# A change to a kernel

A Trainium2 kernel in raw Bass. Each change is traced through the code before it is run; then its result is given, and at the end why.

## The inputs

From the reference program:

~~~python
D_MODEL = 1024
BATCH = 1
SEQ = 1024
DEPTH = 1
MEM_LEN = 256
NORM_EPS = 1e-6
MLA_HEADS = 8
MLA_NOPE_DIM = 64
MLA_ROPE_DIM = 32
MLA_QK_DIM = MLA_NOPE_DIM + MLA_ROPE_DIM
MLA_V_DIM = 64
MLA_Q_RANK = 192
MLA_KV_RANK = 128
ROPE_BASE = 10000.0
Q_BLOCK = 128
HG_HEADS = 4
HG_KEY_DIM = 128
HG_VAL_DIM = 128
HG_CHUNK = 64
MLA_WIDTH = MLA_HEADS * MLA_V_DIM
HG_FWIDTH = HG_HEADS * HG_KEY_DIM
HG_WIDTH = HG_HEADS * HG_VAL_DIM
MIX_WIDTH = MLA_WIDTH + HG_WIDTH
IN_SIZES = (MLA_Q_RANK, MLA_KV_RANK, MLA_ROPE_DIM, HG_FWIDTH, HG_FWIDTH, HG_FWIDTH, HG_WIDTH, HG_WIDTH)
IN_WIDTH = sum(IN_SIZES)
X_HEADS = 4
X_HEAD_DIM = D_MODEL // X_HEADS
MOE_GROUPS = 8
MOE_PER_GROUP = 8
MOE_EXPERTS = MOE_GROUPS * MOE_PER_GROUP
MOE_TOP_K = 2
MOE_HIDDEN = 256
MOE_BLOCK = 128
_first_inputs = first_inputs
SSM_GROUP = 16
SSM_WIDTH = D_MODEL // 2
SSM_GROUPS = SSM_WIDTH // SSM_GROUP
SSM_STATE = 64
CONV_WIDTH = D_MODEL
CONV_K = 3
D_FF = 4 * D_MODEL
DT_MIN = 1e-3
DT_MAX = 1e-1
def setup_inputs(seed=0):
    out = dict(first_inputs(seed))
    for name, value in second_inputs(seed + 1).items():
        if name != "x":
            out[name + "_2"] = value
    return out
def setup_inputs(seed=0):
    import zlib
    import numpy as np
    out = dict(_drawn_inputs(seed))
    spreads = {}
    factors = {'norm_ffn': 8.0,
     'moe_w_group': 3.831,
     'moe_b_group': 8.0,
     'moe_w_expert': 4.103,
     'moe_b_expert': 8.0,
     'moe_w_gate': 3.809,
     'moe_w_up': 3.583,
     'moe_w_down': 3.585,
     'norm_mix_g_2': 59.373,
     'b_in_2': 59.419,
     'lam_re_2': 64.0,
     'lam_im_2': 64.0,
     'log_dt_2': 64.0,
     'ssm_b_re_2': 64.0,
     'ssm_b_im_2': 64.0,
     'ssm_c_re_2': 64.0,
     'ssm_c_im_2': 64.0,
     'ssm_d_2': 200.0,
     'w_glu_a_2': 3.276,
     'w_glu_b_2': 23.905,
     'conv_b_2': 200.0,
     'norm_mlp_g_2': 200.0,
     'norm_final_g_2': 22.885}
    for name, (base, spread) in spreads.items():
        noise = np.random.default_rng([zlib.crc32(name.encode()), seed]).standard_normal(out[name].shape)
        drawn = base * np.exp(spread * noise) if base else spread * noise
        out[name] = jnp.asarray(drawn.astype(out[name].dtype))
    for name, factor in factors.items():
        out[name] = (out[name] * factor).astype(out[name].dtype)
    return out
~~~

## The kernel

This version passes the check below. Parts that the changes do not touch are left out, as marked.

~~~python
import math
from contextlib import ExitStack
import numpy as np
import concourse.bass as bass
from concourse import mybir
P = 128
F32 = mybir.dt.float32
F32R = mybir.dt.float32r
BF16 = mybir.dt.bfloat16
I32 = mybir.dt.int32
ALU = mybir.AluOpType
ACT = mybir.ActivationFunctionType
AX = mybir.AxisListType.X
T = 1024
NT = T // P
D = 1024
KD = D // P
EPS = 1e-6
CH = 512
MH, NOPE, ROPE, VD = 8, 64, 32, 64
# ... lines 21 to 27 left out
MEM = 256
XH, XD = 4, 256
G, PG, E, EH = 8, 8, 64, 256
# ... lines 31 to 53 left out
        self.nc, self.ctx, self.n, self.live, self.spent = nc, ctx, 0, [], []
# ... lines 55 to 76 left out
def sbuf(ctx, nc, name, shape, dt=F32):
# ... lines 78 to 80 left out
    return tensor, nc.alloc_sbuf_tensor_at(other, shape, F32, offset=nc.sbuf_base - 4 * math.prod(shape[1:]))
def psum(ctx, nc, name, banks):
    return ctx.enter_context(nc.psum_tensor(name, [P, banks, CH], F32))
# ... lines 84 to 120 left out
def norm_transpose(c, name, src, dst, gain, tiles, keep=None):
    nc = c.nc
    c.recycle()
    with ExitStack() as ctx:
# ... lines 125 to 129 left out
        squared, scale_ready, row_ready, turned, evacuated = [
            c.sem(f"{name}_{x}") for x in ("squared", "scale_ready", "row_ready", "turned", "evacuated")]
        kept = [c.sem(f"{name}_kept{b}") for b in range(2)]
        with nc.Block() as block:
            @block.scalar
            def _(act):
# ... lines 136 to 139 left out
                nc.scalar.activation(junk[:, 0:1], ssq[:, 0:1], ACT.Copy).then_inc(squared, 1)
# ... lines 141 to 178 left out
def norm_split(c, name, src, dst, gain, tiles, room=None, loads=(), arrived=None, fetch=None,
# ... lines 180 to 187 left out
    with ExitStack() as ctx:
# ... lines 189 to 194 left out
        summed, rooted, inverted, row_ready, turned, high_ready, evacuated = [c.sem(f"{name}_{x}") for x in (
            "summed", "rooted", "inverted", "row_ready", "turned", "high_ready", "evacuated")]
# ... lines 197 to 201 left out
        with nc.Block() as block:
# ... lines 203 to 223 left out
            def _(act):
# ... lines 225 to 240 left out
                for m in range(tiles):
                    act.wait_ge(turned, m + 1)
                    nc.scalar.activation(part(m, 0).bitcast(F32R), sums(m), ACT.Copy).then_inc(high_ready, 1)
# ... lines 244 to 299 left out
    def __init__(self, w, rows, src, evacuate, engine, tokens=None, then=None, finish=None, after=0,
                 ready=None):
        self.w, self.rows, self.evacuate, self.engine, self.then = w, rows, evacuate, engine, then
        self.src, self.nk, self.finish, self.after, self.ready = src, w.shape[1], finish, after, ready
        self.tokens = tokens or (lambda b: slice(b * P, (b + 1) * P))
class Stream:
    def __init__(self, c, ctx, name, kp=2, cuts=2):
# ... lines 307 to 319 left out
    def first_high(self, act, jobs, ready):
        raw, (high, _) = self.first_pieces(self.pieces(jobs)[0][2])
        act.wait_ge(self.c.arrived[0], 16 * (self.c.arrivals[0] + 1))
        self.c.nc.scalar.activation(high.bitcast(F32R), raw, ACT.Copy).then_inc(ready, 1)
    def first_low(self, dve, jobs, ready, done):
        raw, (high, low) = self.first_pieces(self.pieces(jobs)[0][2])
        dve.wait_ge(ready, 1)
        self.c.nc.vector.tensor_tensor(low.bitcast(F32R), raw, high, ALU.subtract).then_inc(done, 1)
def project(c, name, stream, jobs, banks=8, source=None, side=None, following=None, fetch=None):
# ... lines 329 to 331 left out
    n, started, before, precut = len(pieces), stream.started, list(c.arrivals), stream.precut
# ... lines 333 to 336 left out
    with ExitStack() as ctx:
# ... lines 338 to 352 left out
        def make_high(act, s):
# ... lines 354 to 356 left out
            nc.scalar.activation(part(s, 0).bitcast(F32R), raw(s), ACT.Copy).then_inc(high_ready, 1)
# ... lines 358 to 361 left out
        def cut_source(eng, m):
            at = (slice(None), slice(None), slice(m * P, (m + 1) * P))
            high, low = [t[at] for t in jobs[0].src]
            if eng == "scalar":
                nc.scalar.activation(high.bitcast(F32R), source[at], ACT.Copy).then_inc(source_high, 1)
            else:
                nc.vector.wait_ge(source_high, m + 1)
                nc.vector.tensor_tensor(low.bitcast(F32R), source[at], high, ALU.subtract).then_inc(source_low, 1)
# ... lines 370 to 403 left out
        with nc.Block() as block:
# ... lines 405 to 428 left out
            def _(pe):
                for s, (i, first, _) in enumerate(pieces):
                    job = jobs[i]
                    high, low = [t.bitcast(F32R) for t in job.src]
# ... lines 433 to 468 left out
def turn_split(c, name, items, parts):
    nc = c.nc
    c.recycle()
    with ExitStack() as ctx:
        ps = psum(ctx, nc, f"{name}_ps", 8)
        turned, high_ready, emptied = [c.sem(f"{name}_{x}") for x in ("turned", "high_ready", "emptied")]
        sums = lambda n: ps[:, n % 8].rearrange("p (k t) -> p k t", t=P)
        with nc.Block() as block:
# ... lines 477 to 485 left out
            def _(act):
                for n in range(len(items)):
                    act.wait_ge(turned, n + 1)
                    nc.scalar.activation(parts(n)[0].bitcast(F32R), sums(n), ACT.Copy).then_inc(high_ready, 1)
            @block.vector
            def _(dve):
                for n in range(len(items)):
                    dve.wait_ge(high_ready, n + 1)
                    high, low = parts(n)
                    nc.vector.tensor_tensor(low.bitcast(F32R), sums(n), high, ALU.subtract).then_inc(emptied, 1)
def turn(c, name, items, evacuate):
    nc = c.nc
    c.recycle()
    with ExitStack() as ctx:
        ps = psum(ctx, nc, f"{name}_ps", 8)
        turned = c.sem(f"{name}_turned")
        out = [c.sem(f"{name}_out{e}") for e in range(2)]
# ... lines 503 to 522 left out
def attention(c, name, heads, keys, qT, kT, v, out, scale, width):
# ... lines 524 to 529 left out
    with ExitStack() as ctx:
        ps_s = [psum(ctx, nc, f"{name}_scores{b}", nsb) for b in range(2)]
        ps_t = psum(ctx, nc, f"{name}_probsT", nsb)
        ps_o = psum(ctx, nc, f"{name}_out", 2)
        probs = sbuf(ctx, nc, f"{name}_probs", [P, 2, keys])
        probsT = sbuf(ctx, nc, f"{name}_probsT_sb", [P, 2, nk, P])
        top = sbuf(ctx, nc, f"{name}_top", [P, n])
        bias = sbuf(ctx, nc, f"{name}_bias", [P, n])
        total = sbuf(ctx, nc, f"{name}_total", [P, n])
        inv = sbuf(ctx, nc, f"{name}_inv", [P, n])
        scored, bias_ready, probs_ready, turned, mixed, stored = [
            c.sem(f"{name}_{x}") for x in
            ("scored", "bias_ready", "probs_ready", "turned", "mixed", "stored")]
        copied = [c.sem(f"{name}_copied{s}") for s in range(nsb)]
        per = min(nk, 4)
        def copy_bank(eng, copy, i, s):
# ... lines 546 to 548 left out
            copy(probsT[:, i % 2, per * s:per * (s + 1)].rearrange("p j q -> p (j q)"),
                 ps_t[:, s, :per * P]).then_inc(copied[s], 1)
        with nc.Block() as block:
            @block.tensor
            def _(pe):
# ... lines 554 to 563 left out
                def turn_probs(i):
                    pe.wait_ge(probs_ready, i + 1)
                    for s in range(nsb):
                        if i >= 1:
                            pe.wait_ge(copied[s], i)
                        for j in range(per):
                            ins = nc.tensor.transpose(ps_t[:, s, j * P:(j + 1) * P],
                                                      probs[:, i % 2, (per * s + j) * P:(per * s + j + 1) * P],
                                                      c.ident[:])
                        ins.then_inc(turned, 1)
                def mix(i):
                    h, m = divmod(i, NT)
                    for done in copied:
                        pe.wait_ge(done, i + 1)
                    if i >= 2:
                        pe.wait_ge(stored, i - 1)
                    for j in range(nk):
                        ins = nc.tensor.matmul(ps_o[:, i % 2, :width], probsT[:, i % 2, j, :], v(h, j),
                                               start=(j == 0), stop=(j == nk - 1))
                    ins.then_inc(mixed, 1)
# ... lines 584 to 591 left out
            def _(dve):
# ... lines 593 to 598 left out
                def finish(i):
# ... lines 600 to 603 left out
                    nc.vector.tensor_scalar(out(h, m), ps_o[:, i % 2, :width], inv[:, i:i + 1], None,
                                            ALU.mult).then_inc(stored, 1)
# ... lines 606 to 626 left out
def head_pairs(c, name, qT, kT, v, room, mixT, rq):
    nc = c.nc
    c.recycle()
    n, nsb, per = MH * NT, T // CH, CH // P
# ... lines 631 to 635 left out
    with ExitStack() as ctx:
        ps_s = [psum(ctx, nc, f"{name}_scores{b}", nsb) for b in range(2)]
        ps_t = psum(ctx, nc, f"{name}_probsT", nsb)
        ps_o = psum(ctx, nc, f"{name}_out", 2)
        probs = sbuf(ctx, nc, f"{name}_probs", [P, 2, T])
        probsT = [room, sbuf(ctx, nc, f"{name}_probsT_sb", [P, NT, 2, CH])[:]]
        top, bias, total, inv = [sbuf(ctx, nc, f"{name}_{x}", [P, n]) for x in ("top", "bias", "total", "inv")]
        scored, bias_ready, probs_ready, scaled, turned, mixed, stored = [
            c.sem(f"{name}_{x}") for x in
            ("scored", "bias_ready", "probs_ready", "scaled", "turned", "mixed", "stored")]
        copied = [c.sem(f"{name}_copied{s}") for s in range(nsb)]
        def copy_bank(eng, copy, i, s):
# ... lines 648 to 651 left out
            copy(probsT[g % 2][:, per * s:per * (s + 1), e // per, (e % per) * P:(e % per + 1) * P],
                 ps_t[:, s].rearrange("p (j q) -> p j q", q=P)).then_inc(copied[s], 1)
        with nc.Block() as block:
            @block.tensor
            def _(pe):
# ... lines 657 to 664 left out
                def mix(g, j):
                    if j == 0:
                        for s in range(nsb):
                            pe.wait_ge(copied[s], group * (g + 1))
                        if g >= 2:
                            pe.wait_ge(stored, g - 1)
                    for e in range(2):
                        ins = nc.tensor.matmul(ps_o[e * VD:(e + 1) * VD, g % 2], v[:, j, 2 * (g // nsb) + e],
                                               probsT[g % 2][:, j, e], start=(j == 0), stop=(j == NT - 1))
                    if j == NT - 1:
                        ins.then_inc(mixed, 1)
                def turn_probs(i):
                    pe.wait_ge(scaled, i + 1)
                    for s in range(nsb):
                        if i >= 1:
                            pe.wait_ge(copied[s], i)
                        for j in range(per):
                            ins = nc.tensor.transpose(ps_t[:, s, j * P:(j + 1) * P],
                                                      probs[:, i % 2, (per * s + j) * P:(per * s + j + 1) * P],
                                                      c.ident[:])
                        ins.then_inc(turned, 1)
# ... lines 686 to 714 left out
            def _(act):
# ... lines 716 to 723 left out
                def store(g):
                    act.wait_ge(mixed, g + 1)
                    nc.scalar.activation(mixT[:, g // nsb, (g % nsb) * CH:(g % nsb + 1) * CH], ps_o[:, g % 2],
                                         ACT.Copy).then_inc(stored, 1)
# ... lines 728 to 736 left out
def group_norm(c, name, x, sq, ssq, width, gain):
# ... lines 738 to 741 left out
    with nc.Block() as block:
# ... lines 743 to 753 left out
        def _(act):
            act.wait_ge(meaned, 1)
            nc.scalar.activation(ssq, ssq, ACT.Sqrt, bias=c.eps[:, 0:1], scale=1.0 / width).then_inc(rooted, 1)
def wide_norm(c, name, x, junk, ssq, width, gain, store=None):
# ... lines 758 to 761 left out
    with nc.Block() as block:
        @block.scalar
        def _(act):
# ... lines 765 to 769 left out
            nc.scalar.activation(ssq, ssq, ACT.Sqrt, bias=c.eps[:, 0:1], scale=1.0 / width).then_inc(rooted, 1)
# ... lines 771 to 781 left out
        if store:
            @block.sync
            def _(sp):
                out, stored = store
                for m in range(tiles):
                    sp.wait_ge(scaled, m + 1)
                    sp.dma_start(out[:, m], x[:, m, 0]).then_inc(stored, 16)
                sp.wait_ge(stored, 16 * tiles)
# ... lines 790 to 814 left out
def hgrn(c, inputs, q, keep, key, values, queries, out, lies):
# ... lines 816 to 819 left out
    with ExitStack() as ctx:
# ... lines 821 to 830 left out
        merged, turned, copied, update, stepped, summed, evacuated = [per_slot(n) for n in (
# ... lines 832 to 853 left out
        with nc.Block() as block:
# ... lines 855 to 862 left out
            def _(act):
                def step(a, r, h, i):
                    if i < LEVELS:
# ... lines 866 to 869 left out
                        nc.scalar.activation(mine[:, a].rearrange("p (n two w) -> p n two w", two=2, w=w // 2),
                                             operand(key[:, :, h], i), ACT.Copy).then_inc(gathered[a], 1)
# ... lines 872 to 879 left out
                    elif i == LEVELS + 1:
                        act.wait_ge(update[1 - a], 2 * (r + a))
                        for d in range(2):
                            act.wait_ge(turned[a], 2 * r + d + 1)
                            nc.scalar.activation(kdT[:, d], wide(a, d), ACT.Copy).then_inc(copied[a], 1)
                    elif i == LEVELS + 3:
                        act.wait_ge(summed[a], r + 1)
                        nc.scalar.activation(out[:, :, h * HK:(h + 1) * HK], wide(a, 0),
                                             ACT.Copy).then_inc(evacuated[a], 1)
# ... lines 889 to 951 left out
            def _(pe):
                def step(a, r, h, i):
# ... lines 954 to 983 left out
                    elif i == LEVELS + 2:
                        for d in range(2):
                            pe.wait_ge(copied[a], 2 * r + d + 1)
# ... lines 987 to 1020 left out
class RopeTables(Side):
# ... lines 1022 to 1044 left out
    def scalar_steps(self, act):
# ... lines 1046 to 1074 left out
        for d in range(2):
# ... lines 1076 to 1078 left out
            for h in range(HH):
                nc.scalar.activation(self.keep[:, d, h], self.keep[:, d, h], ACT.Identity,
                                     bias=self.lb[:, d, h:h + 1], scale=self.lb1[:, d, h:h + 1])
# ... lines 1082 to 1121 left out
def mla_prepare(c, a, mla_in, side, qn, gains, onorm, values, gate, hT, scratch, qT, kT, v, rq):
# ... lines 1123 to 1125 left out
    at = [0]
# ... lines 1127 to 1136 left out
    ring = [("low", 0)]
# ... lines 1138 to 1142 left out
    with ExitStack() as ctx:
# ... lines 1144 to 1147 left out
        ps_q, ps_kv, ps_t = psum(ctx, nc, "prep_q", 2), psum(ctx, nc, "prep_kv", 2), psum(ctx, nc, "prep_t", 4)
        turned, w_in, q_made, kv_made, tables_made = [c.sem(f"prep_{n}") for n in (
            "turned", "weights_in", "q_made", "kv_made", "tables_made")]
# ... lines 1151 to 1159 left out
        def bank(item, eng=None):
# ... lines 1161 to 1167 left out
        with nc.Block() as block:
# ... lines 1169 to 1174 left out
            def _(pe):
# ... lines 1176 to 1182 left out
                def low(m):
# ... lines 1184 to 1219 left out
            def _(act):
# ... lines 1221 to 1231 left out
                for i in range(NT + 1):
                    if i < NT:
                        kv = ps_kv[:].rearrange("p b (h d) -> p (b h) d", d=NOPE + VD)
# ... lines 1235 to 1246 left out
                        nc.scalar.activation(v[:, i], kv[:, :, NOPE:], ACT.Copy,
                                             scale=side.rstd[:, 1, i:i + 1]).then_inc(v_taken, 1)
                        act.wait_ge(k_summed, i + 1)
                        nc.scalar.activation(rk[:, i], rk[:, i], ACT.Sqrt, bias=side.under[:, i:i + 1],
# ... lines 1251 to 1255 left out
                    if i:
                        for j in range(2):
                            ps, sem = bank(("q", i - 1, j), act)
                            nc.scalar.activation(qT[:, 4 * j:4 * j + 4, (i - 1) * P:i * P],
                                                 ps[:QK].rearrange("p (h t) -> p h t", t=P),
                                                 ACT.Copy).then_inc(sem, 1)
                    if i < NT:
                        act.wait_ge(q_summed, i + 1)
                        nc.scalar.activation(rq[:, :, i], rq[:, :, i], ACT.Sqrt, bias=c.eps[:, 0:1],
# ... lines 1265 to 1268 left out
                        nc.scalar.activation(hT[:, HH:, i * P:(i + 1) * P],
                                             ps.rearrange("p (h t) -> p h t", t=P), ACT.Copy).then_inc(sem, 1)
# ... lines 1271 to 1273 left out
            def _(dve):
                do = c.chain("vector", dve)
                wide = lambda t, n: t.unsqueeze(2).to_broadcast([P, MH, n])
                def take_low(m):
                    ps, sem = bank(("low", m), dve)
# ... lines 1279 to 1299 left out
                for i in range(NT + 1):
                    if i < NT:
# ... lines 1302 to 1308 left out
                        kv = ps_kv[:].rearrange("p b (h d) -> p (b h) d", d=NOPE + VD)
# ... lines 1310 to 1312 left out
                        nc.vector.tensor_tensor(k[i % 2][:, :, 0:NOPE], kv[:, :, 0:NOPE], wide(factor[:, i], NOPE),
# ... lines 1314 to 1356 left out
def mix_first(c, a, x):
    nc = c.nc
    with ExitStack() as ctx:
        s = lambda n, shape, dt=F32: sbuf(ctx, nc, n, shape, dt)
        hT, high = twins(ctx, nc, "mix_hT", "mix_high", [P, KD, T])
# ... lines 1362 to 1369 left out
        lies = lambda n, shape, kb: nc.alloc_sbuf_tensor_at(n, shape, F32, offset=home + 1024 * kb)
        with ExitStack() as hg:
# ... lines 1372 to 1396 left out
            low = lies("mix_low", [P, KD, T], 48)
            pair = (high, low)
            jobs = [Job(w_in[:, :, 0:o], True, pair,
                        lambda b, ps: nc.scalar.activation(mla_in[:, b], ps[:, :o], ACT.Copy), "scalar")]
# ... lines 1401 to 1403 left out
            with low_:
# ... lines 1405 to 1429 left out
                norm_split(c, "mix", x, pair, gain, NT, room[:, :3 * D], fetch=fetch, stream=stream, following=jobs,
# ... lines 1431 to 1441 left out
        with ExitStack() as w_:
            pair = [sbuf(w_, nc, f"mix_out_{n}", [P, KD, T]) for n in ("high", "low")]
# ... lines 1444 to 1454 left out
        at = slice(i * CH, (i + 1) * CH)
        def evacuate(b, ps):
            if back and i == b == 0:
                nc.vector.wait_ge(*back)
            return nc.vector.tensor_tensor(x[:, b, at], ps, x[:, b, at], ALU.add)
        return evacuate
    return [Job(columns(w, i), True, src, add(i), "vector") for i in range(D // CH)]
class MemoryRows:
    TOP = 16 * 1024
    def __init__(self, c, a):
        nc = c.nc
        self.a, self.c = a, c
        at = nc.sbuf_top - self.TOP
# ... lines 1468 to 1474 stand in the diff
        for t, src in ((self.mem[:], a["mem"][0].rearrange("(m p) d -> p m d", p=P)),
                       (self.gains[:, 0], a["norm_mem"].to_broadcast([P, D])),
                       (self.gains[:, 1], a["norm_cross"].to_broadcast([P, D]))):
            sp.dma_start(t, src).then_inc(self.fetched, 16)
class RowsNorm(Side):
    banks = 6
    def __init__(self, c, x, dst, gain, room, ssq, rstd):
        self.c, self.x, self.dst, self.gain, self.ssq, self.rstd = c, x, dst, gain, ssq, rstd
        self.junk, self.normed = room[:, 2 * D:3 * D], room[:, 0:2 * D].rearrange("p (b d) -> p b d", b=2)
        self.summed, self.rooted, self.inverted, self.row_ready, self.turned, self.high_ready, self.split = [
            c.hold_sem(f"x_rows_{n}") for n in (
                "summed", "rooted", "inverted", "row_ready", "turned", "high_ready", "split")]
# ... lines 1487 to 1492 left out
    def scalar(self, act, s):
        nc = self.c.nc
        for m in self.due(s, 1):
            act.wait_ge(self.turned, m + 1)
            nc.scalar.activation(self.part(m, 0).bitcast(F32R), self.sums(m), ACT.Copy).then_inc(self.high_ready, 1)
        for m in self.due(s, -1):
# ... lines 1499 to 1501 left out
            nc.scalar.activation(self.rstd[:, m:m + 1], self.ssq[:, m:m + 1], ACT.Sqrt, bias=self.c.eps[:, 0:1],
                                 scale=1.0 / D).then_inc(self.rooted, 1)
    def vector(self, dve, s):
# ... lines 1505 to 1513 left out
        for m in self.due(s, 1):
            dve.wait_ge(self.high_ready, m + 1)
            nc.vector.tensor_tensor(self.part(m, 1).bitcast(F32R), self.sums(m), self.part(m, 0),
                                    ALU.subtract).then_inc(self.split, 1)
    def tensor(self, pe, s):
        nc = self.c.nc
        for m in self.due(s, 0):
            pe.wait_ge(self.row_ready, m + 1)
            if m >= 3:
                pe.wait_ge(self.split, m - 2)
            for k in range(KD):
                ins = nc.tensor.transpose(self.sums(m)[:, k], self.normed[:, m % 2, k * P:(k + 1) * P], self.c.ident[:])
            ins.then_inc(self.turned, 1)
class KeyNorm(Side):
    def __init__(self, c, kv, q, ssq, q_ssq, squares, junk, gain, other):
        self.c, self.kv, self.q, self.ssq, self.q_ssq, self.gain, self.other = c, kv, q, ssq, q_ssq, gain, other
# ... lines 1530 to 1532 left out
    def keys(self, m):
        return self.kv[:, m, 0:XH * XD].rearrange("p (h d) -> p h d", d=XD)
# ... lines 1535 to 1542 left out
    def vector_steps(self, dve):
# ... lines 1544 to 1546 left out
        for m in range(MEM // P):
# ... lines 1548 to 1554 left out
        for m in range(MEM // P):
# ... lines 1556 to 1558 left out
    def scalar_steps(self, act):
# ... lines 1560 to 1562 left out
        act.wait_ge(self.summed, MEM // P)
        nc.scalar.activation(self.ssq, self.ssq, ACT.Sqrt, bias=self.c.eps[:, 0:1],
# ... lines 1565 to 1575 left out
                if NT * h + m:
                    act.wait_ge(self.q_summed, NT * h + m)
                yield 0.65
def memory_attention(c, name, q, kv, kT, qT, gain, q_ssq, out, rows):
    nc = c.nc
    c.recycle(0)
    high, low = out
    nk, per = MEM // P, CH // P
    n = XH * NT
    place = lambda i: divmod(i, NT)
    probs, probsT = rows.probs, rows.probsT
    items = [("k", m, g) for m in range(nk) for g in range(2)] + [("q", m, g) for g in range(2) for m in range(NT)]
    with ExitStack() as ctx:
        ps_s, ps_t = psum(ctx, nc, f"{name}_scores", 3), psum(ctx, nc, f"{name}_probsT_ps", 2)
        ps_o = psum(ctx, nc, f"{name}_out", 3)
        ring = [ps_o[:, b] for b in range(3)] + [ps_s[:, b] for b in range(3)]
        top, bias, total, inv = [sbuf(ctx, nc, f"{name}_{x}", [P, n]) for x in ("top", "bias", "total", "inv")]
        turned_in, scale_ready, rooted = [c.sem(f"{name}_{x}") for x in ("turned_in", "scale_ready", "rooted")]
        taken_in = [c.sem(f"{name}_taken_in{e}") for e in range(2)]
        scored, bias_ready, probs_ready, divided, turned, high_ready, stored = [c.sem(f"{name}_{x}") for x in (
            "scored", "bias_ready", "probs_ready", "divided", "turned", "high_ready", "stored")]
        mixed = [c.sem(f"{name}_mixed{d}") for d in range(2)]
        copied = [c.sem(f"{name}_copied{e}") for e in range(2)]
        def take_in(eng, e, act):
            for k in range(e, len(items), 2):
                what, m, g = items[k]
                eng.wait_ge(turned_in, k + 1)
                ps = ring[k % 6].rearrange("p (j t) -> p j t", t=P)
                at = (slice(None), slice(4 * g, 4 * g + 4), slice(m * P, (m + 1) * P))
                if what == "q":
                    ins = act(qT[at], ps)
                else:
                    for j in range(2):
                        odd = (slice(None), slice(4 * g + j, 4 * g + 4, 2), at[2])
# ... lines 1610 to 1622 stand in the diff
                for k, (what, m, g) in enumerate(items):
                    if k >= 6:
                        pe.wait_ge(taken_in[k % 2], k // 2 - 2)
                    src = kv if what == "k" else q
                    for j in range(4):
                        ins = nc.tensor.transpose(ring[k % 6][:, j * P:(j + 1) * P],
                                                  src[:, m, (4 * g + j) * P:(4 * g + j + 1) * P], c.ident[:])
                    ins.then_inc(turned_in, 1)
                def scores(i):
                    h, m = place(i)
                    if i == 0:
                        for e in range(2):
                            pe.wait_ge(taken_in[e], len(items) // 2)
                    if i >= 3:
                        pe.wait_ge(probs_ready, i - 2)
                    for j in range(2):
                        ins = nc.tensor.matmul(ps_s[:, i % 3, :MEM], qT[:, 2 * h + j, m * P:(m + 1) * P],
                                               kT[:, 2 * h + j], start=(j == 0), stop=(j == 1))
# ... lines 1641 to 1651 stand in the diff
                    if d == 0:
                        for e in range(2):
                            pe.wait_ge(copied[e], per * (g + 1) // 2)
                    if 2 * g + d >= 3:
                        pe.wait_ge(stored, 2 * g + d - 2)
                    for j in range(nk):
                        at = XH * XD + h * XD + d * P
# ... lines 1659 to 1671 stand in the diff
                dve.wait_ge(rooted, 1)
                do(nc.vector.reciprocal(q_ssq, q_ssq))
                nc.vector.tensor_scalar(q_ssq, q_ssq, XD ** -0.5, None, ALU.mult).then_inc(scale_ready, 1)
                dve.wait_ge(scale_ready, 1)
                take_in(dve, 1, lambda o, t: nc.vector.tensor_copy(o, t))
                def row_max(i):
                    h, m = place(i)
                    dve.wait_ge(scored, i + 1)
                    do(nc.vector.tensor_reduce(top[:, i:i + 1], ps_s[:, i % 3, :MEM], AX, ALU.max))
                    nc.vector.tensor_scalar(bias[:, i:i + 1], top[:, i:i + 1], q_ssq[:, h, m:m + 1], -1.0,
                                            ALU.mult, ALU.mult).then_inc(bias_ready, 1)
# ... lines 1683 to 1689 stand in the diff
                    for d in range(2):
                        dve.wait_ge(high_ready, 2 * g + d + 1)
# ... lines 1692 to 1706 stand in the diff
                take_in(act, 0, lambda o, t: nc.scalar.activation(o, t, ACT.Copy))
# ... lines 1708 to 1716 stand in the diff
                    h, half = divmod(g * per, NT)
                    for d in range(2):
                        act.wait_ge(mixed[d], g + 1)
# ... lines 1720 to 1732 stand in the diff
    rows = c.memory
    with ExitStack() as ctx:
        s = lambda n, shape, dt=F32: sbuf(ctx, nc, n, shape, dt)
        gain, other = s("x_gain", [P, 2]), s("x_other", [P, 2])
        kT = s("x_kT", [P, XH * 2, MEM])
        kv = s("x_kv", [P, MEM // P, kv_cols])
        ssq, q_ssq = s("x_ssq", [P, MEM // P, XH]), s("x_q_ssq", [P, XH, NT])
        hT, high = twins(ctx, nc, "x_hT", "x_high", [P, KD, T])
        low = s("x_low", [P, KD, T])
        q = s("x_q", [P, NT, XH * XD])
        pair = (high, low)
        memT = [nc.alloc_sbuf_tensor_at(f"x_memT{i}", [P, KD, MEM], F32,
                                        offset=nc.sbuf_base - 4 * KD * MEM * (i + 1)) for i in range(2)]
        stream = Stream(c, ctx, "x_w")
        def job(src, dst, i, w, engine):
            copy = (lambda o, t: nc.scalar.activation(o, t, ACT.Copy)) if engine == "scalar" else (
                lambda o, t: nc.vector.tensor_copy(o, t))
            return Job(columns(w, i), True, src, lambda b, ps: copy(dst[:, b, i * CH:(i + 1) * CH], ps), engine)
        kv_jobs = [job(memT, kv, i, a["x_w_kv"][0], "scalar") for i in range(kv_cols // CH)]
# ... lines 1752 to 1762 left out
        norm_split(c, "x_norm", rows.mem, memT, rows.gains[:, 0], MEM // P, room, fetch=fetch,
                   arrived=[(rows.fetched, 48)] * (MEM // P), gain_in=(rows.fetched, 48), stream=stream,
                   following=kv_jobs)
        project(c, "x_kv_up", stream, kv_jobs, banks=MEM // P, following=q_jobs,
                side=RowsNorm(c, x, pair, rows.gains[:, 1], room, s("x_rows_ssq", [P, NT]), s("x_rows_rstd", [P, NT])))
        norms = KeyNorm(c, kv, q, ssq[:], q_ssq[:], kT[:].rearrange("p (a b) t -> p a (b t)", a=XH)[:, :, 0:XD],
                        rows.gains[:, :, 0:XD], gain[:], other[:])
        project(c, "x_q_up", stream, q_jobs, side=norms, following=out_jobs)
        memory_attention(c, "x_attn", q, kv, kT, hT, gain, q_ssq[:], pair, rows)
# ... lines 1772 to 1778 left out
def router(c, a, x, gain, w1, w2, slot_tok, slot_row, oend, weights, xn):
    nc = c.nc
    c.recycle(0)
    NE = G + E
    down = 4 * 2 * (EH // P) * D
    over_weights = lambda name, shape, back: nc.alloc_sbuf_tensor_at(name, shape, F32, offset=nc.sbuf_base - back)
# ... lines 1785 to 1789 left out
    with ExitStack() as ctx:
        s = lambda n, shape, dt=F32: sbuf(ctx, nc, n, shape, dt)
        bias, lg = s("rt_bias", [P, 1, NE]), s("rt_logits", [P, NT, NE])
        loads = [(gain[:], a["norm_ffn"][0].rearrange("(p k) -> p k", p=P)),
                 (wr[:, :, 0:G], a["moe_w_group"][0].rearrange("(p k) n -> p k n", p=P)),
                 (wr[:, :, G:], a["moe_w_expert"][0].rearrange("(p k) n -> p k n", p=P)),
                 (bias[:, 0, 0:G], a["moe_b_group"][0].unsqueeze(0).to_broadcast([P, G])),
                 (bias[:, 0, G:], a["moe_b_expert"][0].unsqueeze(0).to_broadcast([P, E]))]
# ... lines 1798 to 1800 left out
        def over_rows(name, shape):
            nonlocal inside
            t = nc.alloc_sbuf_tensor_at(name, shape, F32, offset=nc.sbuf_base - inside)
# ... lines 1804 to 1813 left out
        prod, rank, low, dst = [room[:, i * NT * E:(i + 1) * NT * E].rearrange("p (m e) -> p m e", e=E)
# ... lines 1815 to 1820 left out
        both, ones, before = s("rt_both", [P, NT, E], BF16), s("rt_ones", [P, P], BF16), s("rt_before", [P, P], BF16)
        nb, high = s("rt_nb", [P, 1, E]), s("rt_high", [P, 1, E])
        dest, blk, pos, val = [s(f"rt_{n}", [P, 2, NT]) for n in ("dest", "blk", "pos", "val")]
        free, rowv, tokv = s("rt_free", [P, NBLK]), s("rt_rowv", [P, NBLK]), s("rt_tokv", [P, NBLK])
        ps, ps_l, ps_b = psum(ctx, nc, "ffn_ps", 4), psum(ctx, nc, "ffn_logitsT_ps", 2), psum(ctx, nc, "ffn_logits_ps", 2)
        gain_loaded, loaded, summed, rooted, inverted, row_ready, turned, evacuated, made, taken, back, logits_ready = [
            c.sem(f"ffn_{n}") for n in ("gain_loaded", "loaded", "summed", "rooted", "inverted", "row_ready", "turned",
                                        "evacuated", "logits_made", "logits_taken", "logits_back", "logits_ready")]
# ... lines 1829 to 1836 left out
        def take(act, h):
            act.wait_ge(made, 4 * (h + 1))
            nc.scalar.activation(lgT[:, h * CH:(h + 1) * CH], ps_l[:NE, h], ACT.Copy).then_inc(taken, 1)
        with nc.Block() as block:
# ... lines 1841 to 1861 left out
            def _(act):
                def root(m):
# ... lines 1864 to 1868 left out
                    nc.scalar.activation(rstd[:, m:m + 1], ssq[:, m:m + 1], ACT.Sqrt, bias=c.eps[:, 0:1],
# ... lines 1870 to 1880 left out
                for k, t in enumerate((ex, m2)):
                    act.wait_ge(exps, k + 1)
                    nc.scalar.activation(t[:], t[:], ACT.Exp).then_inc(exps_done, 1)
            @block.vector
            def _(dve):
# ... lines 1886 to 1902 left out
                for h in range(2):
                    dve.wait_ge(back, h + 1)
                    nc.vector.tensor_tensor(lg[:, 4 * h:4 * h + 4], ps_b[:, h, :4 * NE].rearrange(
                        "p (m n) -> p m n", n=NE), bias[:].to_broadcast([P, 4, NE]), ALU.add).then_inc(logits_ready, 1)
# ... lines 1907 to 1943 left out
                do(v.tensor_tensor(high[:], oend[:], nb[:], ALU.subtract))
                do(v.tensor_scalar(high[:], high[:], float(P), float(E * CAP - CAP), ALU.mult, ALU.add))
                do(v.tensor_copy(rank.rearrange("p m e -> p (m e)"), ps_r[:, 0]))
                do(v.tensor_scalar(low, rank, float(CAP), None, ALU.is_lt))
                do(v.tensor_tensor(first_slot[:], first_slot[:], high[:], ALU.subtract))
                do(v.tensor_tensor(low, low, first_slot[:].to_broadcast([P, NT, E]), ALU.mult))
                do(v.tensor_tensor(dst, rank, high[:].to_broadcast([P, NT, E]), ALU.add))
                do(v.tensor_tensor(dst, dst, low, ALU.add))
# ... lines 1952 to 2027 left out
def load_expert_weights(sp, a, weights, w, parts, expert, before=(lambda: None, lambda: None)):
# ... lines 2029 to 2038 left out
class ExpertSteps:
    def __init__(self, c, ctx, name, a, xn, y, gain, slot_tok, slot_row, depth, small, parts, slots, weights=None, like=None):
# ... lines 2041 to 2155 left out
    def take_result(self, act, n, b, use):
        act.wait_ge(self.down_done, n + 1)
        earlier = b - self.small
        wait_for(act, self.scattered[earlier % self.depth], 16 * use + (16 if earlier >= 0 else 0))
        self.nc.scalar.activation(self.res[:, b % self.small].rearrange("p (h n) -> p h n", n=CH), self.ps_y[:],
                                  ACT.Copy).then_inc(self.res_ready, 1)
# ... lines 2162 to 2306 left out
class ExpertSums:
# ... lines 2308 to 2316 left out
    def store(self, sp, m):
        sp.dma_start(self.residual[:, m * D:(m + 1) * D], self.x[:, m]).then_inc(self.moved, 16)
# ... lines 2319 to 2330 left out
    def scalar(self, act, m):
# ... lines 2332 to 2335 left out
        self.nc.scalar.activation(row, row, ACT.Copy, scale=self.c.shares[1][:, m:m + 1]).then_inc(self.shared, 1)
# ... lines 2337 to 2386 left out
class Spaces:
    def __init__(self, c, a, relaid, u, first, second, third, small, first_free):
# ... lines 2389 to 2400 left out
        at = 6656 + S5_RAW
# ... lines 2402 to 2423 left out
        hold = lambda names: [c.hold_sem(f"s5_{x}") for x in names.split()]
# ... lines 2425 to 2457 left out
class Convolution(Side):
    def __init__(self, c, convolve, source, high, low):
        self.c, self.convolve, self.source, self.high, self.low = c, convolve, source, high, low
# ... lines 2461 to 2470 left out
    def scalar_steps(self, act):
# ... lines 2472 to 2474 left out
        for k in range(KD):
            self.c.nc.scalar.activation(self.high[:, k].bitcast(F32R), self.source[:, k],
                                        ACT.Copy).then_inc(self.high_ready, 1)
# ... lines 2478 to 2488 left out
class Gelu(Side):
    banks = 4
    def __init__(self, c, y, z, high, low):
        self.c, self.y, self.z, self.high, self.low = c, y, z, high, low
# ... lines 2493 to 2511 left out
    def scalar_steps(self, act):
# ... lines 2513 to 2516 left out
        for n in range(SJ):
# ... lines 2518 to 2520 left out
            nc.scalar.activation(self.high[:, :, n::SJ].bitcast(F32R), self.sums(n), ACT.Copy).then_inc(
# ... lines 2522 to 2555 left out
class Parameters(Side):
# ... lines 2557 to 2568 left out
    def scalar_steps(self, act):
# ... lines 2570 to 2572 left out
        nc.scalar.activation(dt, dt, ACT.Exp).then_inc(x.dt_ready, 1)
        act.wait_ge(x.angle_ready, 1)
        nc.scalar.activation(x.rho, x.size, ACT.Exp, scale=float(SJ)).then_inc(x.trig_ready, 1)
        nc.scalar.activation(x.root, x.size, ACT.Exp).then_inc(x.trig_ready, 1)
# ... lines 2577 to 2664 left out
class Recurrence(Side):
    banks, per = 4, 4
# ... lines 2667 to 2768 left out
    def scalar_steps(self, act):
        x, nc = self.x, self.x.nc
        def take(n, out, ps, ready):
            act.wait_ge(x.made, n + 1)
            nc.scalar.activation(out, ps, ACT.Copy).then_inc(ready, 1)
# ... lines 2774 to 2921 left out
def mix_second(c, a, x):
# ... lines 2923 to 2926 left out
    with ExitStack() as ctx:
# ... lines 2928 to 2936 left out
        with ExitStack() as early:
            s = lambda n, shape, dt=F32: sbuf(early, nc, n, shape, dt)
            laid = s("m2_laid", [P, 9, KD])
            bias, cw, cb = laid[:, 0:5], laid[:, 5:8], laid[:, 8]
            ubias = s("m2_ubias", [P, SG, SC])
            high, glu = twins(early, nc, "m2_high", "m2_glu", [P, KD, T])
# ... lines 2943 to 3025 left out
def mlp_second(c, a, x):
    nc = c.nc
    with ExitStack() as ctx:
        s = lambda n, shape, dt=F32: sbuf(ctx, nc, n, shape, dt)
        normed = (s("mlp_high", [P, KD, T]), s("mlp_low", [P, KD, T]))
        per = CH // P
# ... lines 3032 to 3036 left out
        def up(j):
# ... lines 3038 to 3040 left out
            def finish(b):
                high, low = [t[:, b // 2, (b % 2) * CH:(b % 2 + 1) * CH] for t in hidden[j % 2]]
# ... lines 3043 to 3059 left out
def final_norm(c, a, x):
    nc = c.nc
    c.recycle()
    with ExitStack() as ctx:
# ... lines 3064 to 3069 left out
        with nc.Block() as block:
            @block.sync
            def _(sp):
                sp.dma_start(gain[:], a["norm_final_g_2"].unsqueeze(0).to_broadcast([P, D])).then_inc(gain_in, 16)
                for m in range(NT):
                    sp.wait_ge(scaled, m + 1)
                    sp.dma_start(out[:, m], x[:, m]).then_inc(c.stored, 16)
                sp.wait_ge(c.stored, 16 * NT)
# ... lines 3078 to 3100 left out
def program(nc, a, out, stages=("mix", "cross", "moe", "mix2", "mlp", "final")):
    with ExitStack() as ctx:
        c = Core(nc, ctx)
        c.out, c.stored = out, c.hold_sem("result_stored")
# ... lines 3105 to 3107 left out
        c.ident, c.ones, c.before, c.row = [sbuf(ctx, nc, n, [P, P]) for n in ("ident", "ones", "before", "row")]
# ... lines 3109 to 3114 left out
        if "final" not in stages:
            with nc.Block() as block:
                @block.sync
                def _(sp):
                    sp.dma_start(out[0].rearrange("(m p) d -> p m d", p=P), x[:]).then_inc(c.stored, 16)
                    sp.wait_ge(c.stored, 16)
# ... lines 3121 to 3137 left out
~~~

## The check

Each version is built for the chip and then run in the instruction-level simulator with its race detector on. The run must end, and the outputs must be finite and agree with the reference within bounds. A version can fail by a data race, a semaphore race, a deadlock, NaN or inf, wrong values, a read of memory that it has not written, or a refusal by the build. The simulator fills memory that was never written with NaN and refuses most reads of bytes that still belong to an earlier tile. The race detector takes semaphore waits and drains, with what follows from them, as order. Queue order serves between TensorE's matmuls and transposes, except in the row-tile case below; on another engine it does not order a compute instruction's write after an earlier compute instruction's read, whatever the distance. It also counts as data races, when nothing orders them, two engines on one PSUM bank and 32-partition quadrant, reads included; two matmuls from different row tiles of one tiling mode into one bank and quadrant; and two Pool instructions in which different Q7 cores both read or both write the same 16 partitions, the cores being counted from each operand's start partition. A wait on an engine's compute instruction covers its earlier compute instructions. Most reads of SBUF or PSUM bytes last written under another tensor's name are refused, padding included.

## Change 1, to the kernel above

~~~diff
--- before.py
+++ after.py
@@ -1468,7 +1468,7 @@
         self.mem = nc.alloc_sbuf_tensor_at("x_mem", [P, MEM // P, D], F32, offset=at)
         self.gains = nc.alloc_sbuf_tensor_at("x_gains", [P, 2, D], F32, offset=at + 4 * D * MEM // P)
         self.probsT = nc.alloc_sbuf_tensor_at("x_probsT", [P, 2, MEM // P, CH], F32, offset=at)
-        self.probs = nc.alloc_sbuf_tensor_at("x_probs", [P, 3, MEM], F32, offset=at + 8 * 1024)
+        self.probs = nc.alloc_sbuf_tensor_at("x_probs", [P, 4, MEM], F32, offset=at + 8 * 1024)
         self.fetched = c.hold_sem("memory_fetched")
     def fetch(self, sp):
         a = self.a
@@ -1610,13 +1610,14 @@
                         ins = (nc.scalar.activation(kT[odd], ps[:, j::2], ACT.Copy, scale=gain[:, j:j + 1]) if e == 0
                                else nc.vector.tensor_scalar(kT[odd], ps[:, j::2], gain[:, j:j + 1], None, ALU.mult))
                 ins.then_inc(taken_in[e], 1)
+        slot = lambda i: ps_t[:, i % 2, (i // 2 % 2) * MEM:(i // 2 % 2 + 1) * MEM]
         def copy_probs(eng, copy, i):
             eng.wait_ge(turned, i + 1)
             g, e = divmod(i, per)
             if g >= 2:
                 eng.wait_ge(mixed[1], g - 1)
             copy(probsT[:, g % 2, :, e * P:(e + 1) * P],
-                 ps_t[:, i % 2, :MEM].rearrange("p (j t) -> p j t", t=P)).then_inc(copied[i % 2], 1)
+                 slot(i).rearrange("p (j t) -> p j t", t=P)).then_inc(copied[i % 2], 1)
         with nc.Block() as block:
             @block.tensor
             def _(pe):
@@ -1641,11 +1642,11 @@
                     ins.then_inc(scored, 1)
                 def turn_probs(i):
                     pe.wait_ge(divided, i + 1)
-                    if i >= 2:
-                        pe.wait_ge(copied[i % 2], i // 2)
+                    if i >= 4:
+                        pe.wait_ge(copied[i % 2], i // 2 - 1)
                     for j in range(nk):
-                        ins = nc.tensor.transpose(ps_t[:, i % 2, j * P:(j + 1) * P],
-                                                  probs[:, i % 3, j * P:(j + 1) * P], c.ident[:])
+                        ins = nc.tensor.transpose(slot(i)[:, j * P:(j + 1) * P],
+                                                  probs[:, i % 4, j * P:(j + 1) * P], c.ident[:])
                     ins.then_inc(turned, 1)
                 def mix(g, d):
                     h = g * per // NT
@@ -1659,13 +1660,13 @@
                         ins = nc.tensor.matmul(ps_o[:, (2 * g + d) % 3], kv[:, j, at:at + P],
                                                probsT[:, g % 2, j], start=(j == 0), stop=(j == nk - 1))
                     ins.then_inc(mixed[d], 1)
-                for i in range(n + per + 1):
+                for i in range(n + per + 2):
                     if i < n:
                         scores(i)
-                    if 2 <= i <= n + 1:
-                        turn_probs(i - 2)
-                    if i >= per + 3 and (i - per - 3) % per in (0, 1):
-                        mix(*divmod(i - per - 3, per))
+                    if 3 <= i <= n + 2:
+                        turn_probs(i - 3)
+                    if i >= per + 4 and (i - per - 4) % per in (0, 1):
+                        mix(*divmod(i - per - 4, per))
             @block.vector
             def _(dve):
                 do = c.chain("vector", dve)
@@ -1683,7 +1684,7 @@
                 def divide(i):
                     dve.wait_ge(probs_ready, i + 1)
                     do(nc.vector.reciprocal(inv[:, i:i + 1], total[:, i:i + 1]))
-                    nc.vector.tensor_scalar(probs[:, i % 3], probs[:, i % 3], inv[:, i:i + 1], None,
+                    nc.vector.tensor_scalar(probs[:, i % 4], probs[:, i % 4], inv[:, i:i + 1], None,
                                             ALU.mult).then_inc(divided, 1)
                 def store(g):
                     h, half = divmod(g * per, NT)
@@ -1692,15 +1693,15 @@
                         at = (slice(None), 2 * h + d, slice(half * P, half * P + CH))
                         nc.vector.tensor_tensor(low[at].bitcast(F32R), ps_o[:, (2 * g + d) % 3], high[at],
                                                 ALU.subtract).then_inc(stored, 1)
-                for i in range(n + per + 2):
+                for i in range(n + per + 3):
                     if i < n:
                         row_max(i)
                     if 1 <= i <= n:
                         divide(i - 1)
-                    if 3 <= i <= n + 2 and i % 2 == 0:
-                        copy_probs(dve, nc.vector.tensor_copy, i - 3)
-                    if i >= per + 5 and (i - per - 5) % per == 0:
-                        store((i - per - 5) // per)
+                    if 4 <= i <= n + 3 and i % 2:
+                        copy_probs(dve, nc.vector.tensor_copy, i - 4)
+                    if i >= per + 6 and (i - per - 6) % per == 0:
+                        store((i - per - 6) // per)
             @block.scalar
             def _(act):
                 nc.scalar.activation(q_ssq, q_ssq, ACT.Sqrt, bias=c.eps[:, 0:1], scale=1.0 / XD).then_inc(rooted, 1)
@@ -1708,9 +1709,9 @@
                 def exps(i):
                     h, m = place(i)
                     act.wait_ge(bias_ready, i + 1)
-                    if i >= 3:
-                        act.wait_ge(turned, i - 2)
-                    nc.scalar.activation(probs[:, i % 3], ps_s[:, i % 3, :MEM], ACT.Exp, bias=bias[:, i:i + 1],
+                    if i >= 4:
+                        act.wait_ge(turned, i - 3)
+                    nc.scalar.activation(probs[:, i % 4], ps_s[:, i % 3, :MEM], ACT.Exp, bias=bias[:, i:i + 1],
                                          scale=q_ssq[:, h, m:m + 1], accum_out=total[:, i:i + 1]).then_inc(
                                              probs_ready, 1)
                 def split(g):
@@ -1720,13 +1721,13 @@
                         at = (slice(None), 2 * h + d, slice(half * P, half * P + CH))
                         nc.scalar.activation(high[at].bitcast(F32R), ps_o[:, (2 * g + d) % 3],
                                              ACT.Copy).then_inc(high_ready, 1)
-                for i in range(n + per + 2):
+                for i in range(n + per + 3):
                     if i < n:
                         exps(i)
-                    if 3 <= i <= n + 2 and i % 2:
-                        copy_probs(act, lambda o, t: nc.scalar.activation(o, t, ACT.Copy), i - 3)
-                    if i >= per + 5 and (i - per - 5) % per == 0:
-                        split((i - per - 5) // per)
+                    if 4 <= i <= n + 3 and i % 2 == 0:
+                        copy_probs(act, lambda o, t: nc.scalar.activation(o, t, ACT.Copy), i - 4)
+                    if i >= per + 6 and (i - per - 6) % per == 0:
+                        split((i - per - 6) // per)
 def cross_first(c, a, x):
     nc = c.nc
     kv_cols = 2 * XH * XD
~~~

### Trace

1. Hunks in order.
 - `x_probs` goes from 3 to 4 slots of MEM.
 - New `slot(i)`: bank `i % 2` of `ps_t`, half `(i // 2) % 2`. `copy_probs` reads it.
 - `turn_probs`: the wait changes from `copied[i % 2] >= i // 2` (from i = 2) to `i // 2 - 1` (from i = 4). It writes `slot(i)` and reads `probs[:, i % 4]`.
 - PE loop: turns move to lag 3, mixes to lag per + 4, length n + per + 2.
 - `divide` uses `i % 4`.
 - DVE loop: copies move to lag 4 with parity flipped, store to per + 6.
 - `exps`: writes `i % 4`, waits `turned >= i - 3` from i = 4.
 - ACT loop: copies to lag 4 with parity flipped, split to per + 6.

2. Space of `x_probs`. The tensor is 4 * 256 * 4 = 4096 bytes per partition at `at + 8 * 1024`, ending at at + 12288, inside TOP = 16384. `x_probsT` takes 2 * 2 * 512 * 4 = 8192 bytes from `at`, so it ends where probs starts. The added slot lies over `gains[:, 0]` (at + 8192 to at + 12288). The last printed use of those bytes is as `KeyNorm` scratch, in the project call before `memory_attention`. `exps(3)` writes slot 3 under the name x_probs before `divide(3)` reads it. No space fault and no stale read appears.

3. Geometry of `slot`. MEM = 256 fp32 is 1024 bytes, so two halves fill one 2 KiB bank. Items 0 to 5 fall as follows: 0 is bank 0 half 0, 1 is bank 1 half 0, 2 is bank 0 half 1, 3 is bank 1 half 1, 4 is bank 0 half 0, 5 is bank 1 half 0. Each transpose writes columns `j * P` for j = 0, 1 within the half. The rearrange to `[P, 2, 128]` matches. PSUM stays at 3 + 2 + 3 = 8 banks. Access by PE, ACT and DVE is legal.

4. Which engine copies which item? DVE copies at odd i, item i - 4, so odd items. ACT copies at even i, so even items. `copied[0]` is therefore incremented by ACT alone and `copied[1]` by DVE alone. The two parity flips agree with the lag moving from 3 to 4, and no semaphore has two sources.

5. Are the bytes of a half reused safely? `turn_probs(4)` waits `copied[0] >= 1`, which is copy(0). `turn_probs(6)` waits for 2, which is copy(2). `turn_probs(31)` waits `copied[1] >= 14`, and the 14th odd copy is item 27. Item i - 4 is always covered, so the same half is never overwritten early.

6. Is the probs ring safe? `exps(4)` writes slot 0 after `turned >= 1`, so after turn(0), which follows divide(0). `exps(31)` waits 28, which is item 27 in slot 3. The score bank `i % 3` keeps its wait `probs_ready >= i - 2`. These reuses are ordered.

7. Does the longer pipeline deadlock or drop work? n = XH * NT = 32, per = 4. Turns run at i = 3 to 34. Mix (g, d) is at i = 4g + 8 + d, the last, (7, 1), at 37, and `range(38)` holds it. Split and store for g = 7 are at i = 38, inside `range(39)`. Copy 31 is at DVE i = 35. Mix(0, 0) at PE i = 8 needs copies 0 to 3. Copy 3 is at DVE i = 7, behind `row_max(7)`, and `scores(7)` is issued by PE at i = 7. Copy 2 is at ACT i = 6. In the middle, mix(3, 1) at i = 21 needs `stored >= 5`, which is store(2)'s first half at DVE i = 18, needing split(2) at ACT i = 18 and mix(2, 1) at PE i = 17. `exps(i)` needs item i - 4 turned, at PE i - 1. No cycle follows.

8. Is the `probsT` ring ordered? Copy for g waits `mixed[1] >= g - 1`, which is mix(g - 2, 1). Mix(g) waits `copied[e] >= 2(g + 1)`. The slot `g % 2` is closed both ways.

9. Now the bank as a whole: does anything order `turn_probs(i)` against `copy_probs(i - 2)`, which uses the other half of the same bank? For i = 2 there is no copied wait at all, because of `if i >= 4`. Turn(2) writes bank 0 half 1 over all 128 partitions. Copy(0) on ACT reads bank 0 half 0. The Trainium skill's PSUM page states that a collision goes by bank and 32-partition quadrant, disjoint columns included, so the half offset gives no protection.

10. Could another wait supply the order copy(0) before turn(2)? PE reaches turn(2) at i = 5, after `scores(5)`, which waits `probs_ready >= 4`, that is `exps(3)`. Turn(2) waits `divided >= 3`, which is `divide(2)` at DVE i = 3, needing `exps(2)`. Copy(0) sits on ACT at i = 4, behind `exps(4)`. Everything PE has waited on precedes copy(0) in ACT order. The first mix, which waits on copied, comes at PE i = 8. No printed wait places copy(0) before turn(2).

11. Could the reverse order hold, turn(2) before copy(0)? Copy(0) waits `turned >= 1`, which covers turn(0) only. `exps(4)` before it waits `bias_ready >= 5` and `turned >= 1`. `row_max(4)` needs `scored >= 5`, from `scores(4)` at PE i = 4, before turn(2) in PE order. So ACT does not wait for turn(2) before copy(0), and the pair is unordered both ways.

12. Does it recur? For i = 6, turn(6) at PE i = 9 waits `copied[0] >= 2`, copies 0 and 2. Mix(0, 0) at i = 8 also covers up to item 3. Copy(4), bank 0, is on ACT at i = 8 and needs only `turned >= 5`. It remains open against turn(6). For i = 3, copy(1) on DVE against turn(3) in bank 1 is open too, since `divide(3)` at DVE i = 4 precedes copy(1) at i = 5. The removed strength of the wait, `copied >= i // 2`, was what ordered these.

13. Weighing. Indices, space, parity, drain counts and byte reuse all close. The bank pair transpose(i) with copy(i - 2) stays without order from turn(2) on, and the detector counts two engines on one bank and quadrant as a data race. No deadlock or earlier refusal precedes it. The forecast is a PSUM bank conflict, first between turn(2) on PE and copy(0) on ACT in bank 0 of `ps_t`.

Verdict before the run: it fails with a data race (chance of passing: 3 in 100).

### Result

The version failed with a data race.

~~~text
PsumBankConflict: PSUM bank conflict (core 0): Activation READ(x_attn_probsT_ps) and the earlier PE WRITE(x_attn_probsT_ps) both use PSUM bank 3, partitions 0-31, and nothing orders them: the earlier instruction is PE instruction #3834 and engine Activation is only synchronized with PE instructions through #3828.
Prior Instruction I-8362 :  PE Matmult out=[dt.float32@x_attn_probsT_ps_set+384:[[1024, 128], [1, 128]]] in=[dt.float32@ident_set:[[128, 128], [1, 128]], dt.float32@x_probs_53_set+640:[[1024, 128], [1, 128]]] start_tensor_calc=True stop_tensor_calc=True is_transpose=True tile_size=(128, 128) tile_position=(0, 0)  update:S[x_attn_turned_136]++1
Current Instruction I-9015 : ACT Activation wait:S[x_attn_turned_136]>=1 out=[dt.float32@x_probsT_52_set:[[2048, 128], [512, 2], [1, 128]]] in=[dt.float32@x_attn_probsT_ps_set:[[1024, 128], [1, 256]], 0, 1, 0] func=ActivationFunctionType.Copy  update:S[x_attn_copied0_141]++1
~~~

## Trying a fix

Steps 9 to 11 found this fault. PE #3834, out +384 and probs +640, is `turn_probs(2)` at j = 1. The ACT read is copy 0, ordered only through #3828, the end of `scores(4)`. Bank reuse must wait for copy i - 2, whichever half it reads.

~~~diff
--- before.py
+++ after.py
@@ -1643,6 +1643,6 @@
                 def turn_probs(i):
                     pe.wait_ge(divided, i + 1)
-                    if i >= 4:
-                        pe.wait_ge(copied[i % 2], i // 2 - 1)
+                    if i >= 2:
+                        pe.wait_ge(copied[i % 2], i // 2)
                     for j in range(nk):
                         ins = nc.tensor.transpose(slot(i)[:, j * P:(j + 1) * P],
~~~

Turn(2) now waits for copy 0, and every later turn for copy i - 2, the last reader of its bank. That copy is issued at i + 2 on its engine and needs only turns before i, while turn(i) is at PE i + 3, so no cycle appears. The four probability slots and longer lags stay. Each counted increment has one source engine and remains ordered. The remaining risk is a fault hidden in left-out lines or in the shifted tail. Chance of passing: 93 in 100.

The patched version passed the check.

The pass confirms that `copied[i % 2] >= i // 2` from turn 2 on orders each bank's reuse; the patched version was not run on a chip. It cures the fault. It gives up writing one half of a bank during a copy of the other; the four slots and longer lags stay. The forecast's "needs only turns before i" is false: from item 8 `copy_probs` also waits `mixed[1] >= g - 1`, met earlier on PE.

## Why change 1 failed

The deciding rule is in the check's text and the Trainium skill's PSUM page: accesses by two engines must be ordered by bank and 32-partition quadrant, not by address. Before the change, `copied[i % 2] >= i // 2` ordered each turn from turn 2 on after the copy of item i - 2.

A chip would be exposed too (not run). The page reports `PSUM_COLLISION` and wrong reads for overlapping accesses, disjoint columns included.

The trace in hindsight. The forecast was right. Steps 9 to 11 decided it.

Step 2 has a false part: "The last printed use of those bytes is as `KeyNorm` scratch". The added slot is at + 11264 to at + 12288, which is `gains[:, 0]` columns 768 to 1023. `KeyNorm` gets only `rows.gains[:, :, 0:XD]`, columns 0 to 255. The last printed use of the added slot's bytes is `rows.gains[:, 0]`, the gain handed to `norm_split`; `RowsNorm` gets `rows.gains[:, 1]`. The verdict does not rest on it.

Step 10 misreads a wait: `scores(5)` waits `probs_ready >= 3`, from `i - 2`, which is `exps(2)`, not `exps(3)`. Its conclusion stands, since either one precedes copy(0) in ACT order. Step 7 asks too much of `stored >= 5`: the first half of store(2) needs only the d = 0 half of split(2) and mix(2, 0) at PE i = 16, not mix(2, 1). The absence of a cycle is unaffected.

The later pairs of step 12, turn(6) with copy(4) and turn(3) with copy(1), are not named by the message. The patched version orders both: turn(6) waits `copied[0] >= 3` and turn(3) waits `copied[1] >= 1`.

To carry over. When a PSUM bank is cut into halves so that a reuse wait can be loosened, check the new wait against the latest other-engine access to the whole bank and quadrant, not only to the same half.
